# Prompt attention: beat-based schedule with lagged value products, logits issued one item ahead, the two sigmoids split, and a ten-slot weight ring

A Trainium2 kernel in raw Bass, reviewed for correctness before it was run.

## The reference

~~~python
import jax, jax.numpy as jnp
from jax import lax
import numpy as np
D_MODEL = 1024
BATCH = 1
SEQ = 2048
DEPTH = 2
DEC_BATCH = 8
DEC_SEQ = 4
PAST_LEN = 2048
PAGE_SIZE = 128
N_A_LAYERS = DEPTH // 2
N_B_LAYERS = DEPTH - N_A_LAYERS
GLA_HEADS = 4
GLA_DK = D_MODEL // 2
GLA_DV = D_MODEL
GLA_DK_HEAD = GLA_DK // GLA_HEADS
GLA_DV_HEAD = GLA_DV // GLA_HEADS
GLA_GATE_RANK = 16
GLA_TAU = 16.0
GLA_CHUNK = 64
SB_HEADS = 16
SB_HEAD_DIM = D_MODEL // SB_HEADS
SB_WIDTH = SB_HEADS * SB_HEAD_DIM
SB_BIAS_INIT = -7.0
Q_BLOCK = 128
RMS_EPS = 1e-6
kernel_name = "yoco_gla_stickbreaking_step"
def rmsnorm(x, g):
    xf = x.astype(jnp.float32)
    y = xf * lax.rsqrt(jnp.mean(xf * xf, axis=-1, keepdims=True) + RMS_EPS)
    return (y * g.astype(jnp.float32)).astype(x.dtype)
def gla_mixer(hn, s0, w_in, w_a2, b_a, g_head, w_out):
    Bn, T, _ = hn.shape
    f32 = jnp.float32
    proj = hn @ w_in
    q, k, v, g, lr = jnp.split(
        proj, [GLA_DK, 2 * GLA_DK, 2 * GLA_DK + GLA_DV, 2 * GLA_DK + 2 * GLA_DV], axis=-1)
    log_a = jax.nn.log_sigmoid((lr @ w_a2 + b_a).astype(f32)) / GLA_TAU
    L = min(GLA_CHUNK, T)
    nc = -(-T // L)
    pad = nc * L - T
    def chunks(a, dh):
        a = jnp.pad(a.astype(f32), ((0, 0), (0, pad), (0, 0)))
        return a.reshape(Bn, nc, L, GLA_HEADS, dh)
    qc = chunks(q, GLA_DK_HEAD) * (GLA_DK_HEAD ** -0.5)
    kc = chunks(k, GLA_DK_HEAD)
    vc = chunks(v, GLA_DV_HEAD)
    b = jnp.cumsum(chunks(log_a, GLA_DK_HEAD), axis=2)
    b_last = b[:, :, -1:]
    q_t = qc * jnp.exp(b)
    k_t = kc * jnp.exp(-b)
    k_e = kc * jnp.exp(b_last - b)
    causal = jnp.tril(jnp.ones((L, L), dtype=bool))
    p = jnp.einsum('bnihd,bnjhd->bnhij', q_t, k_t)
    p = jnp.where(causal, p, 0.0)
    o_intra = jnp.einsum('bnhij,bnjhe->bnihe', p, vc)
    ds = jnp.einsum('bnjhd,bnjhe->nbhde', k_e, vc)
    decay = jnp.exp(b_last[:, :, 0]).transpose(1, 0, 2, 3)
    def step(s, inp):
        d, dsn = inp
        return d[..., None] * s + dsn, s
    s_fin, s_entry = lax.scan(step, s0.astype(f32), (decay, ds))
    o_inter = jnp.einsum('bnihd,nbhde->bnihe', q_t, s_entry)
    o = (o_intra + o_inter).reshape(Bn, nc * L, GLA_HEADS, GLA_DV_HEAD)[:, :T]
    o = rmsnorm(o, g_head).reshape(Bn, T, GLA_DV) * jax.nn.silu(g.astype(f32))
    return o.astype(hn.dtype) @ w_out, s_fin.astype(s0.dtype)
def sb_block(q_blk, q_start, k, v, bias):
    qb = q_blk.shape[1]
    s_len = k.shape[1]
    q_pos = q_start + jnp.arange(qb)
    k_pos = jnp.arange(s_len)
    valid = k_pos[None, :] < q_pos[:, None]
    z = jnp.einsum('bqhd,bkhd->bhqk', q_blk, k) + bias[None, :, None, None]
    lneg = jnp.where(valid, jax.nn.log_sigmoid(-z), 0.0)
    suffix = lax.cumsum(lneg, axis=3, reverse=True) - lneg
    w = jnp.where(valid, jnp.exp(jax.nn.log_sigmoid(z) + suffix), 0.0)
    return jnp.einsum('bhqk,bkhd->bqhd', w, v)
def sb_attention(q, k, v, bias, q_offset):
    Bn, T, H, dh = q.shape
    qb = min(Q_BLOCK, T)
    nb = T // qb
    q_blocks = q.reshape(Bn, nb, qb, H, dh).transpose(1, 0, 2, 3, 4)
    starts = q_offset + qb * jnp.arange(nb, dtype=jnp.int32)
    bias = bias.astype(jnp.float32)
    out = lax.map(lambda a: sb_block(a[0], a[1], k, v, bias), (q_blocks, starts))
    return out.transpose(1, 0, 2, 3, 4).reshape(Bn, T, H, dh)
def run_trunk(x, s_init, past_k, past_v, pos0, g_norm_a, w_in_a, w_alpha2, b_alpha, g_head_a,
              w_out_a, g_kv, w_kv, g_norm_b, w_in_b, b_sb, w_out_b, g_final):
    Bn, T, _ = x.shape
    f32 = jnp.float32
    h = x
    new_s = []
    k_sh = v_sh = keys = vals = None
    for layer in range(DEPTH):
        if layer < N_A_LAYERS:
            i = layer
            out, s_new = gla_mixer(rmsnorm(h, g_norm_a[i]), s_init[i], w_in_a[i], w_alpha2[i],
                                   b_alpha[i], g_head_a[i], w_out_a[i])
            h = h + out
            new_s.append(s_new)
        else:
            if layer == N_A_LAYERS:
                kv = rmsnorm(h, g_kv) @ w_kv
                k_sh = kv[..., :SB_WIDTH].reshape(Bn, T, SB_HEADS, SB_HEAD_DIM)
                v_sh = kv[..., SB_WIDTH:].reshape(Bn, T, SB_HEADS, SB_HEAD_DIM)
                if past_k is None:
                    keys, vals = k_sh.astype(f32), v_sh.astype(f32)
                else:
                    keys = jnp.concatenate([past_k.astype(f32), k_sh.astype(f32)], axis=1)
                    vals = jnp.concatenate([past_v.astype(f32), v_sh.astype(f32)], axis=1)
            i = layer - N_A_LAYERS
            proj = rmsnorm(h, g_norm_b[i]) @ w_in_b[i]
            q = proj[..., :SB_WIDTH].reshape(Bn, T, SB_HEADS, SB_HEAD_DIM).astype(f32) * (SB_HEAD_DIM ** -0.5)
            gate = proj[..., SB_WIDTH:].astype(f32)
            o = sb_attention(q, keys, vals, b_sb[i], pos0).reshape(Bn, T, SB_WIDTH) * jax.nn.silu(gate)
            h = h + o.astype(h.dtype) @ w_out_b[i]
    return rmsnorm(h, g_final), jnp.stack(new_s), k_sh, v_sh
def setup_inputs(seed: int = 0) -> dict:
    key = jax.random.key(seed)
    ks = jax.random.split(key, 20)
    n_pages = PAST_LEN // PAGE_SIZE
    n_used = DEC_BATCH * n_pages
    n_phys = n_used + n_used // 4
    a_in = 2 * GLA_DK + 2 * GLA_DV + GLA_GATE_RANK
    nrm = jax.random.normal
    f32 = jnp.float32
    page_table = jax.random.permutation(ks[5], n_phys)[:n_used].reshape(DEC_BATCH, n_pages).astype(jnp.int32)
    return {
        "x_prompt": nrm(ks[0], (BATCH, SEQ, D_MODEL), f32),
        "x_sample": nrm(ks[1], (DEC_BATCH, DEC_SEQ, D_MODEL), f32),
        "state_gla": nrm(ks[2], (N_A_LAYERS, DEC_BATCH, GLA_HEADS, GLA_DK_HEAD, GLA_DV_HEAD), f32),
        "cache_k": nrm(ks[3], (n_phys, PAGE_SIZE, SB_HEADS, SB_HEAD_DIM), f32),
        "cache_v": nrm(ks[4], (n_phys, PAGE_SIZE, SB_HEADS, SB_HEAD_DIM), f32),
        "page_table": page_table,
        "g_norm_a": 1.0 + 0.05 * nrm(ks[6], (N_A_LAYERS, D_MODEL), f32),
        "w_in_a": nrm(ks[7], (N_A_LAYERS, D_MODEL, a_in), f32) * D_MODEL ** -0.5,
        "w_alpha2": nrm(ks[8], (N_A_LAYERS, GLA_GATE_RANK, GLA_DK), f32) * GLA_GATE_RANK ** -0.5,
        "b_alpha": 0.1 * nrm(ks[9], (N_A_LAYERS, GLA_DK), f32),
        "g_head_a": 1.0 + 0.05 * nrm(ks[10], (N_A_LAYERS, GLA_DV_HEAD), f32),
        "w_out_a": nrm(ks[11], (N_A_LAYERS, GLA_DV, D_MODEL), f32) * GLA_DV ** -0.5,
        "g_kv": 1.0 + 0.05 * nrm(ks[12], (D_MODEL,), f32),
        "w_kv": nrm(ks[13], (D_MODEL, 2 * SB_WIDTH), f32) * D_MODEL ** -0.5,
        "g_norm_b": 1.0 + 0.05 * nrm(ks[14], (N_B_LAYERS, D_MODEL), f32),
        "w_in_b": nrm(ks[15], (N_B_LAYERS, D_MODEL, 2 * SB_WIDTH), f32) * D_MODEL ** -0.5,
        "b_sb": SB_BIAS_INIT + 0.5 * nrm(ks[18], (N_B_LAYERS, SB_HEADS), f32),
        "w_out_b": nrm(ks[16], (N_B_LAYERS, SB_WIDTH, D_MODEL), f32) * SB_WIDTH ** -0.5,
        "g_final": 1.0 + 0.05 * nrm(ks[17], (D_MODEL,), f32),
    }
def reference(x_prompt, x_sample, state_gla, cache_k, cache_v, page_table, g_norm_a, w_in_a, w_alpha2,
              b_alpha, g_head_a, w_out_a, g_kv, w_kv, g_norm_b, w_in_b, b_sb, w_out_b, g_final):
    weights = (g_norm_a, w_in_a, w_alpha2, b_alpha, g_head_a, w_out_a, g_kv, w_kv, g_norm_b, w_in_b, b_sb,
               w_out_b, g_final)
    s_zero = jnp.zeros((N_A_LAYERS, x_prompt.shape[0], GLA_HEADS, GLA_DK_HEAD, GLA_DV_HEAD), x_prompt.dtype)
    y_prompt, state_gla_prompt, k_prompt, v_prompt = run_trunk(x_prompt, s_zero, None, None, 0, *weights)
    n_seq, n_pages = page_table.shape
    past_len = n_pages * cache_k.shape[1]
    past_k = cache_k[page_table].reshape(n_seq, past_len, SB_HEADS, SB_HEAD_DIM)
    past_v = cache_v[page_table].reshape(n_seq, past_len, SB_HEADS, SB_HEAD_DIM)
    y_sample, state_gla_sample, k_sample, v_sample = run_trunk(x_sample, state_gla, past_k, past_v, past_len, *weights)
    return (y_prompt, y_sample, state_gla_prompt, state_gla_sample, k_prompt, v_prompt, k_sample, v_sample)
_drawn_inputs = setup_inputs
def setup_inputs(seed=0):
    import zlib
    import numpy as np
    out = dict(_drawn_inputs(seed))
    spreads = {}
    factors = {'cache_k': 2.708, 'g_norm_b': 8.0, 'b_sb': 7.609}
    for name, (base, spread) in spreads.items():
        noise = np.random.default_rng([zlib.crc32(name.encode()), seed]).standard_normal(out[name].shape)
        drawn = base * np.exp(spread * noise) if base else spread * noise
        out[name] = __import__('jax').numpy.asarray(drawn.astype(out[name].dtype))
    for name, factor in factors.items():
        out[name] = (out[name] * factor).astype(out[name].dtype)
    return out
~~~

## The kernel before

This version passed the check below.

Parts that the change does not touch are left out, as marked.

~~~python
from contextlib import ExitStack
import numpy as np
import concourse.bass as bass
from concourse import mybir
ALU = mybir.AluOpType
ACT = mybir.ActivationFunctionType
F32 = mybir.dt.float32
F32R = mybir.dt.float32r
BF16 = mybir.dt.bfloat16
I32 = mybir.dt.int32
ds = bass.ds
P = 128
D = 1024
KD = D // P
SEQ = 2048
NSEQ, TSEQ = 8, 4
SMP = NSEQ * TSEQ
TOK = SEQ + SMP
SPAN = 416
NT = SEQ // P
BANK = 512
NCH = SEQ // BANK
GH, DK, DV = 4, 128, 256
RANK = 16
CHUNK = 64
NCK = SEQ // CHUNK
TAU = 16.0
NH, HD = 16, 64
PAIRS = NH // 2
PAGE = 128
EPS = 1e-6
MASKED = -1e30
def over_tiles(engine, step, skip_first=False):
    if not skip_first:
        step(0, 0, 0)
# ... lines 36 to 46 left out
class Scope:
# ... lines 48 to 50 left out
    def close(self):
        self.nc.clear_and_free_semaphores(self.used)
        self.nc.all_engine_barrier()
    def sb(self, name, shape, dt=F32):
        return self.stack.enter_context(self.nc.sbuf_tensor(f"{self.prefix}_{name}", shape, dt))
    def ps(self, name, shape, dt=F32):
        return self.stack.enter_context(self.nc.psum_tensor(f"{self.prefix}_{name}", shape, dt))
    def sem(self, name):
        sem = self.nc.alloc_semaphore(f"{self.prefix}_{name}")
# ... lines 60 to 79 left out
def normalise_project(nc, c, name, x_tile, job, tail):
    w_in, g, blocks, dst = job
    with ExitStack() as stack:
# ... lines 83 to 135 left out
        def _(act):
            def parts(t):
                n = rows_of(t)
                for u in (2 * t, 2 * t + 1):
                    act.wait_ge(turned, u + 1)
                    act.activation(x_hi[:, part(u), t * P:t * P + n],
                                   turned_ps[:, u % turn_ring, :].rearrange("p (k n) -> p k n", n=P)[:, :, 0:n],
                                   ACT.Copy).then_inc(x_hi_made, 1)
            act.wait_ge(eps_set, 1)
            for t in range(n_tiles):
                n, b = rows_of(t), t % 2
                act.wait_ge(h_in[t % h_ring], 16 * (t // h_ring + 1))
                if t >= 2:
                    act.wait_ge(turned, 2 * (t - 1))
                    act.wait_ge(rstd_made, t - 1)
                act.activation(xn[0:n, b, :], h[0:n, t % h_ring, :], ACT.Square,
# ... lines 152 to 206 left out
        def _(pe):
# ... lines 208 to 215 left out
            for t in range(n_tiles):
                n, b = rows_of(t), t % 2
                pe.wait_ge(xn_made, t + 1)
                for u in (2 * t, 2 * t + 1):
                    if u >= turn_ring:
                        pe.wait_ge(x_lo_made, u - turn_ring + 1)
                    for j in range(half):
                        k = (u % 2) * half + j
                        mm = pe.transpose(turned_ps[:, u % turn_ring, j * P:j * P + n], xn[0:n, b, k * P:(k + 1) * P],
                                          c.ident[0:n, 0:n])
                    mm.then_inc(turned, 1)
                for q in range(n_spans):
                    if tiles_of(q) == t:
# ... lines 229 to 249 left out
def project(nc, c, name, xnT, jobs):
    with ExitStack() as stack:
# ... lines 252 to 267 left out
        n_spans = len(spans)
        def over_blocks(engine, step, skip_first=False):
            done = 0
            for j, (_, _, blocks, _, _) in enumerate(jobs):
# ... lines 272 to 309 left out
        def _(dve):
            dve.wait_ge(gain_in, 16 * len(jobs))
            def step(j, jb, n, i, b, width):
                dve.wait_ge(w_in[b], 16 * i + 16)
# ... lines 314 to 357 left out
        def _(pool):
            def step(j, jb, n, i, b, width):
                pool.wait_ge(copied, n * n_spans + n_spans)
                pool.wait_ge(gain_in, 16 * len(jobs))
                _, _, _, dst, row = jobs[j]
                pool.dma_start(dst[ds(jb * P + row, width), :], out[0:width, b, :]).then_inc(stored[b], 16)
# ... lines 364 to 367 left out
def gla(nc, c, projT, w_alpha2, b_alpha, g_head, state_in, state_prompt, state_sample, o_out):
# ... lines 369 to 372 left out
    with ExitStack() as stack:
# ... lines 374 to 388 left out
        S = s.sb("S", [P, 4, DV])
# ... lines 390 to 461 left out
        START = -1
        ONE, TWO, FOUR = 1, 2, 4
        N_PREP, N_EXP = 8, 5
        STEPS = (((4, 1),), ((5, 1), (6, 1)), ((7, 1), (0, 2), (1, 2), (2, 2)), ((3, 2),))
        ROOTS, NORMS = (7, 11, 15, NT), (8, 12, NT, NT)
# ... lines 467 to 484 left out
        def _(sp):
            def span(h, u):
                at, n = u * BANK, span_size(u)
                sp.dma_start(qT[:, u, 0:n], projT[ds(h * DK + q_rows, DK), at:at + n]).then_inc(in_q[u], 16)
                sp.dma_start(kT[:, u, 0:n], projT[ds(h * DK + k_rows, DK), at:at + n]).then_inc(in_k[u], 16)
                for j, row, sem in ((2, g_rows, in_g[u]), (0, v_rows, in_v[u])):
                    sp.dma_start(vgT[:, u, j:j + 2, 0:n],
# ... lines 492 to 701 left out
        def _(dve):
# ... lines 703 to 705 left out
            def run(h, items):
# ... lines 707 to 753 left out
                for kind, off, *x in items:
# ... lines 755 to 786 left out
                    if k == 1:
# ... lines 788 to 791 left out
                        for i, (at, m) in enumerate(parts):
                            dve.wait_ge(logit_mm, h * 5 + (at_l + i + 1))
                            dve.tensor_scalar(logit[:, at:at + m], logit_ps[:, 0:m], bias[:, 0:1], None,
                                              ALU.add).then_inc(logit_cp, 1)
                        dve.wait_ge(logit_cp, h * 5 + (at_l + len(parts) + ONE))
                        dve.scalar_tensor_tensor(out=work[:, 0:n], in0=logit[:, 0:n], scalar=-1.0, in1=logit[:, 0:n],
                                                 op0=ALU.mult, op1=ALU.max).then_inc(prep, 1)
                    elif k == 3:
                        dve.wait_ge(expd, he + (e0 + 2))
                        dve.wait_ge(prep, hp + (p0 + 1))
                        dve.scalar_tensor_tensor(out=logit[:, 0:n], in0=logit[:, 0:n], scalar=0.0, in1=work[:, 0:n],
                                                 op0=ALU.min, op1=ALU.subtract).then_inc(prep, 1)
                        dve.wait_ge(prep, hp + (p0 + 2))
                        dve.tensor_tensor_scan(b_sum[:, 0:n], keep[:, 0:n], logit[:, 0:n], 0.0, ALU.mult,
# ... lines 806 to 815 left out
                    elif k == 6:
                        dve.wait_ge(in_q[u], loads)
                        dve.wait_ge(expd, he + (e0 + 3))
                        dve.scalar_tensor_tensor(out=qT[:, u, 0:n], in0=qT[:, u, 0:n], scalar=scale, in1=work[:, 0:n],
                                                 op0=ALU.mult, op1=ALU.mult).then_inc(prep, 1)
                        dve.wait_ge(in_k[u], loads)
                        dve.tensor_tensor(ktT[:, u, 0:n], kT[:, u, 0:n], logit[:, 0:n], ALU.mult).then_inc(prep, 1)
                        dve.wait_ge(expd, he + (e0 + 4))
# ... lines 824 to 829 left out
            over_heads(dve, run)
def out_project(nc, c, name, o_in, transposed, w_out, residual, h_out, xnT=None, gain=None, y_out=None):
    with ExitStack() as stack:
        s = Scope(nc, stack, name)
# ... lines 834 to 910 left out
        def _(dve):
# ... lines 912 to 938 left out
            def copy_x(t, i, b):
# ... lines 940 to 943 left out
                dve.tensor_scalar(xT[:, b, :, 0:n], t_ps[:, :].rearrange("p (k n) -> p k n", n=P)[:, :, 0:n],
                                  1.0, None, ALU.mult).then_inc(x_copied, 1)
            def step(t, i, b):
                n = rows_of(t)
# ... lines 948 to 970 left out
        def _(pe):
            def turn(t, i, b):
                n = rows_of(t)
                pe.wait_ge(o_in_sem[b], 16 * i + 16)
# ... lines 975 to 987 left out
            def products(t, i, b):
# ... lines 989 to 992 left out
                for j in range(D // BANK):
                    for k in range(KD):
                        if by_part and j == 0:
                            pe.wait_ge(w_lo_made, k + 1)
                        for w, x in ((w_hi, oT_hi), (w_lo, oT_hi), (w_hi, oT_lo)):
                            mm = pe.matmul(y_ps[:, b, j * BANK:(j + 1) * BANK], x[:, b, k, :],
                                           w[:, k, j * BANK:(j + 1) * BANK],
                                           start=(k == 0 and w is w_hi and x is oT_hi),
                                           stop=(k == KD - 1 and x is oT_lo))
                mm.then_inc(y_made, 1)
            def step(t, i, b):
                if not transposed:
                    turn(t, i, b)
                if from_tile(t, 1):
                    products(t - 1, lagged(i, b), 1 - b)
                if xnT is not None and from_tile(t, 2):
                    turn_x(t - 2, i - 1, b)
            over_tiles(pe, step)
            products(NT, NT // 2, 0)
            if xnT is not None:
                turn_x(NT - 1, NT // 2 - 1, 1)
                turn_x(NT, NT // 2, 0)
        @block.gpsimd
        def _(pool):
            def step(t, i, b):
                n = rows_of(t)
                if h_out is not None:
                    pool.wait_ge(h_made, t + 1)
                    pool.wait_ge(eps_set, 1)
                    pool.dma_start(h_out(t), h[0:n, b, :]).then_inc(h_stored[b], 16)
                pool.wait_ge(x_copied if xnT is not None else xn_made, t + 1)
                pool.wait_ge(eps_set, 1)
                if xnT is not None:
                    pool.dma_start(xnT.rearrange("(k p) n -> p k n", p=P)[:, :, ds(t * P, n)],
                                   xT[:, b, :, 0:n]).then_inc(x_stored[b], 16)
                else:
                    pool.dma_start(y_out(t), xn[0:n, b, :]).then_inc(x_stored[b], 16)
            over_tiles(pool, step)
            for stored in ([h_stored] if h_out is not None else []) + [x_stored]:
                pool.wait_ge(stored[0], 16 * (NT // 2 + 1))
                pool.wait_ge(stored[1], 16 * (NT // 2))
PHASES = ("first", "below", "middle", "above", "rest")
def logit_steps(phase):
    spans = {
        "first": [(t, 0, (t + 1) * P, False) for t in range(0, 4)]
        + [(t, 1024, (t + 1) * P, False) for t in range(8, 12)],
        "below": [(t, 0, 1024, True) for t in range(8, 12)],
        "middle": [(t, 0, (t + 1) * P, False) for t in range(4, 8)],
        "above": [(t, 1024, (t + 1) * P, False) for t in range(12, 16)],
        "rest": [(t, 0, 1024, True) for t in range(12, 16)],
    }[phase]
    return [(t, h, lo, hi, carried) for t, lo, hi, carried in spans for h in range(2)]
def value_steps(phase):
    return {
        "first": [(0, j) for j in range(3, -1, -1)] + [(2, j) for j in range(11, 7, -1)],
        "below": [(2, j) for j in range(7, -1, -1)],
        "middle": [(1, j) for j in range(7, -1, -1)],
        "above": [(3, j) for j in range(15, 7, -1)],
        "rest": [(3, j) for j in range(7, -1, -1)],
    }[phase]
def attention_schedule():
    phases = [(pair, phase) for pair in range(PAIRS) for phase in PHASES]
    order = [("z", 0, "first", *x) for x in logit_steps("first")]
    order += [("turn", 0, m) for m in range(4)] + [("silu", 0, 0), ("silu", 0, 2)]
    pending = None
    for n in range(1, len(phases) + 1):
        made = [("z", *phases[n], *x) for x in logit_steps(phases[n][1])] if n < len(phases) else []
        pair, phase = phases[n - 1]
        values = [("a", pair, phase, *x) for x in value_steps(phase)]
        lead, done = 3 * len(made) // 8, 0
        for i, z in enumerate(made + [None]):
            if z is not None:
                order.append(z)
            if z is None:
                want = len(values)
            elif i < lead:
                want = 0
            else:
                want = len(values) * (i + 1 - lead) // (len(made) - lead)
            for a in values[done:want]:
                order.append(a)
                if pending:
                    order.append(pending)
                    _, p, g = pending
                    if g in (0, 2):
                        order.append(("silu", p, g + 1))
                    elif p + 1 < PAIRS:
                        order.append(("silu", p + 1, g - 1))
                    pending = None
                if a[3:] in ((0, 0), (1, 0), (2, 0), (3, 0)):
                    pending = ("gate", pair, a[3])
                if pair + 1 < PAIRS and phase in ("middle", "above") and a[4] % 4 == 2:
                    m = (0 if phase == "middle" else 2) + (0 if a[4] % 8 > 4 else 1)
                    order.append(("turn", pair + 1, m))
            done = want
    order.append(pending)
    return order
def prompt_attention(nc, c, projT, b_sb, k_out, v_out, oT):
    k_rows, v_rows, q_rows, g_rows = 0, D, 2 * D, 3 * D
    order = attention_schedule()
    z_items = [x for x in order if x[0] == "z"]
    a_items = [x for x in order if x[0] == "a"]
    ring_items = [x for x in order if x[0] in ("a", "turn")]
    gates = [x[1:] for x in order if x[0] == "gate"]
    z_no = {x: n for n, x in enumerate(z_items)}
    a_no = {x: n for n, x in enumerate(a_items)}
    ring_no = {x: n for n, x in enumerate(ring_items)}
    gate_no = {x: n for n, x in enumerate(gates)}
    silu_no = {x[1:]: n for n, x in enumerate(x for x in order if x[0] == "silu")}
    assert [x[1:] for x in order if x[0] == "silu"] == gates
    def phase_no(pair, phase):
        return len(PHASES) * pair + PHASES.index(phase)
    z_end = {phase_no(x[1], x[2]): n + 1 for n, x in enumerate(z_items)}
    ring_end = {phase_no(x[1], x[2]): n + 1 for n, x in enumerate(ring_items) if x[0] == "a"}
    value_end = {x[1]: n + 1 for n, x in enumerate(a_items)}
    turn_end = {x[1]: n + 1 for n, x in enumerate(ring_items) if x[0] == "turn"}
    def ends_above(x):
        return x[5] == 1024
    products, weights, saved = [0], [0], [0]
    for _, _, _, t, h, lo, hi, carried in z_items:
        products.append(products[-1] + (2 if hi - lo > BANK else 1))
        weights.append(weights[-1] + (2 if carried else 1))
        saved.append(saved[-1] + (1 if lo else 0))
    save_no = {}
    for n, x in enumerate(z_items):
        if ends_above(x):
            save_no[x[1], x[3], x[4]] = saved[n] + 1
    made_for = {}
    for n, x in enumerate(z_items):
        made_for[phase_no(x[1], x[2]), x[3] // 4] = weights[n + 1]
    n_rest = 4
    with ExitStack() as stack:
        s = Scope(nc, stack, "att")
        k2 = s.sb("k2", [P, 2, 2, SEQ])
        q2 = s.sb("q2", [P, NCH, 2, BANK])
        raw_k, raw_v = s.sb("raw_k", [P, SEQ]), s.sb("raw_v", [P, SEQ])
        k_tok, v_tok = s.sb("k_tok", [P, NT, P]), s.sb("v_tok", [P, 2, NT, P])
        raw_g, silu, out = (s.sb(n, [P, 2, BANK]) for n in ("raw_g", "silu", "out"))
        w = s.sb("w", [P, 2, 2, 4, 1024])
        rest = s.sb("rest", [P, n_rest, 1024 + 1])
        carry = s.sb("carry", [P, 8])
        wT = s.sb("wT", [P, 2, 2, BANK])
        bias = s.sb("bias", [P, 2, NH])
        z_ps = s.ps("z", [P, 2, 1024])
        wT_ps = s.ps("wT_acc", [P, 2, BANK])
        o_ps, zero = s.ps("o_acc", [P, BANK]), s.ps("zero", [P, BANK])
        bias_in, setup = s.sem("bias_in"), s.sem("setup")
        in_k, in_q, in_raw_k, in_raw_v, in_g = s.sems("in_k", 2), s.sems("in_q", NCH), s.sem("in_raw_k"), s.sem("in_raw_v"), \
            s.sems("in_g", 2)
        kv_stored, out_stored = s.sem("kv_stored"), s.sems("out_stored", 2)
        turned, copied = s.sems("turned", 2), s.sems("copied", 2)
        z_made, pass_made, sig_made, scanned, carry_saved, w_made, valued, gated, gate_sig, silu_made = (s.sem(n) for n in (
            "z_made", "pass_made", "sig_made", "scanned", "carry_saved", "w_made", "valued", "gated", "gate_sig", "silu_made"))
        block = stack.enter_context(nc.Block())
        def weight(pair, phase, h, t, at, size):
            at += BANK if phase == "first" and t >= 8 else 0
            return w[:, phase_no(pair, phase) % 2, h, t % 4, at:at + size]
        def carry_of(t, h):
            return carry[:, 2 * (t % 4) + h:2 * (t % 4) + h + 1]
        @block.sync
        def _(sp):
            def load_k(pair):
                for h in range(2):
                    row = k_rows + pair * P + h * HD
                    for half in range(2):
                        sp.dma_start(k2[half * HD:(half + 1) * HD, pair % 2, h, :], projT[row:row + HD, 0:SEQ]
                                     ).then_inc(in_k[pair % 2], 16)
            def load_q(pair, g):
                for h in range(2):
                    row = q_rows + pair * P + h * HD
                    for half in range(2):
                        sp.dma_start(q2[half * HD:(half + 1) * HD, g, h, :],
                                     projT[row:row + HD, g * BANK:(g + 1) * BANK]).then_inc(in_q[g], 16)
            def load_raw(pair):
                for dst, row, sem in ((raw_k, k_rows, in_raw_k), (raw_v, v_rows, in_raw_v)):
                    sp.dma_start(dst[:, :], projT[row + pair * P:row + (pair + 1) * P, 0:SEQ]).then_inc(sem, 16)
            def load_gate(n):
                pair, g = gates[n]
                row = g_rows + pair * P
                sp.dma_start(raw_g[:, n % 2, :], projT[row:row + P, g * BANK:(g + 1) * BANK]).then_inc(in_g[n % 2], 16)
# ... lines 1173 to 1182 left out
            for kind, pair, *x in order:
                if kind == "z":
                    phase, t, h, lo, hi, _ = x
                    n = z_no[(kind, pair, *x)]
                    if n + 1 == z_end[phase_no(pair, phase)]:
                        sp.wait_ge(z_made, products[n + 1])
                        if phase != "above" and pair + 1 < PAIRS:
                            load_q(pair + 1, {"first": 0, "below": 2, "middle": 1, "rest": 3}[phase])
# ... lines 1191 to 1199 left out
                elif kind == "gate":
                    n = gate_no[(pair, x[0])]
                    sp.wait_ge(gated, n + 1)
                    sp.dma_start(oT[pair * P:(pair + 1) * P, x[0] * BANK:(x[0] + 1) * BANK], out[:, n % 2, :]
                                 ).then_inc(out_stored[n % 2], 16)
                    if n + 2 < len(gates):
                        load_gate(n + 2)
            sp.wait_ge(kv_stored, 32 * PAIRS)
            for b in range(2):
                sp.wait_ge(out_stored[b], 16 * (len(gates) // 2))
        @block.tensor
        def _(pe):
            def turn_weights(pair, phase, g, j):
                first_tile = max(4 * g, j)
                at = (j - 8 if phase in ("first", "above") and g >= 2 else j) * P
                ring = ring_no[("a", pair, phase, g, j)]
                pe.wait_ge(w_made, made_for[phase_no(pair, phase), g])
                for h in range(2):
                    pe.wait_ge(copied[h], ring)
                    for t in range(first_tile, 4 * g + 4):
                        mm = pe.transpose(wT_ps[:, h, (t % 4) * P:(t % 4 + 1) * P],
                                          weight(pair, phase, h, t, at, P), c.ident[:, :])
                    mm.then_inc(turned[h], 1)
            def multiply_values(pair, phase, g, j):
                item = ("a", pair, phase, g, j)
                lo, n = max(0, j - 4 * g) * P, a_no[item]
                if j == 4 * g + 3:
                    pe.wait_ge(gated, gate_no[(pair, g)])
                for h in range(2):
                    pe.wait_ge(copied[h], ring_no[item] + 1)
                if j == 4 * g + 3:
                    pe.wait_ge(copied[1], turn_end[pair])
                for h in range(2):
                    pe.matmul(o_ps[h * HD:(h + 1) * HD, lo:BANK], v_tok[:, pair % 2, j, h * HD:(h + 1) * HD],
                              wT[:, h, n % 2, lo:BANK], start=(j == 4 * g + 3), stop=(j == 0),
                              skip_group_check=True).then_inc(valued, 1)
            behind = None
            for kind, pair, *x in order:
                if kind == "z":
                    phase, t, h, lo, hi, carried = x
                    n = z_no[(kind, pair, *x)]
                    pe.wait_ge(in_k[pair % 2], 64 * (pair // 2 + 1))
                    pe.wait_ge(in_q[t // 4], 64 * (pair + 1))
                    if n >= 2:
                        pe.wait_ge(sig_made, n - 1)
                    size = hi - lo
                    if not carried:
                        pe.matmul(z_ps[:, n % 2, size - P:size], c.ident_bf[:, :], c.diag_mask[:, :], start=True,
                                  stop=False, skip_group_check=True)
                    for half, at in enumerate(range(0, size, BANK)):
                        rows, end = slice(half * HD, (half + 1) * HD), min(at + BANK, size)
                        pe.matmul(z_ps[:, n % 2, at:end], q2[rows, t // 4, h, (t % 4) * P:(t % 4 + 1) * P],
                                  k2[rows, pair % 2, h, lo + at:lo + end], start=carried or end < size, stop=True,
                                  skip_group_check=True).then_inc(z_made, 1)
                elif kind == "turn":
                    m, = x
                    ring = ring_no[(kind, pair, m)]
                    for e, (src, sem) in enumerate(((raw_k, in_raw_k), (raw_v, in_raw_v))):
                        pe.wait_ge(sem, 16 * (pair + 1))
                        pe.wait_ge(copied[e], ring)
                        for j in range(4):
                            mm = pe.transpose(wT_ps[:, e, j * P:(j + 1) * P], src[:, (4 * m + j) * P:(4 * m + j + 1) * P],
                                              c.ident[:, :])
                        mm.then_inc(turned[e], 1)
                elif kind == "a":
                    turn_weights(pair, *x)
                    if behind:
                        multiply_values(*behind)
                    behind = (pair, *x)
            multiply_values(*behind)
        @block.scalar
        def _(act):
            act.wait_ge(setup, 3)
            for kind, pair, *x in order:
                if kind == "z":
                    phase, t, h, lo, hi, carried = x
                    n, size, head = z_no[(kind, pair, *x)], hi - lo, 2 * pair + h
                    if n >= n_rest:
                        act.wait_ge(w_made, weights[n - n_rest + 1])
                        if saved[n - n_rest + 1]:
                            act.wait_ge(carry_saved, saved[n - n_rest + 1])
                    act.wait_ge(z_made, products[n + 1])
                    act.activation(rest[:, n % n_rest, 1024 - size:1024], z_ps[:, n % 2, 0:size], ACT.Sigmoid,
                                   bias=bias[:, 1, head:head + 1], scale=-HD ** -0.5).then_inc(pass_made, 1)
                    if phase_no(pair, phase) >= 2:
                        act.wait_ge(turned[h], ring_end[phase_no(pair, phase) - 2])
                    act.activation(weight(pair, phase, h, t, 0, size), z_ps[:, n % 2, 0:size], ACT.Sigmoid,
                                   bias=bias[:, 0, head:head + 1], scale=HD ** -0.5).then_inc(sig_made, 1)
                elif kind == "turn":
                    m, = x
                    act.wait_ge(turned[0], ring_no[(kind, pair, m)] + 1)
                    if m == 0 and pair:
                        act.wait_ge(kv_stored, 32 * pair)
                    act.activation(k_tok[:, 4 * m:4 * m + 4, :], wT_ps[:, 0, :].rearrange("p (t n) -> p t n", n=P),
                                   ACT.Copy).then_inc(copied[0], 1)
                elif kind == "a":
                    phase, g, j = x
                    n, lo = a_no[(kind, pair, *x)], max(0, j - 4 * g) * P
                    act.wait_ge(turned[0], ring_no[(kind, pair, *x)] + 1)
                    if n >= 2:
                        act.wait_ge(valued, 2 * (n - 1))
                    act.activation(wT[:, 0, n % 2, lo:BANK], wT_ps[:, 0, lo:BANK], ACT.Copy).then_inc(copied[0], 1)
                elif kind == "silu":
                    n = silu_no[(pair, x[0])]
                    act.wait_ge(in_g[n % 2], 16 * (n // 2 + 1))
                    if n >= 2:
                        act.wait_ge(gated, n - 1)
                    act.activation(silu[:, n % 2, :], raw_g[:, n % 2, :], ACT.Sigmoid).then_inc(gate_sig, 1)
        @block.vector
        def _(dve):
            dve.memset(zero[:, 0:1], 0.0).then_inc(setup, 1)
            dve.memset(rest[:, :, 1024:], 1.0).then_inc(setup, 1)
            dve.wait_ge(bias_in, 16)
            dve.tensor_scalar(bias[:, 1, :], bias[:, 0, :], -1.0, None, ALU.mult).then_inc(setup, 1)
            dve.wait_ge(setup, 3)
            for kind, pair, *x in order:
                if kind == "z":
                    phase, t, h, lo, hi, carried = x
                    n, size = z_no[(kind, pair, *x)], hi - lo
                    dve.wait_ge(pass_made, n + 1)
                    if carried:
# ... lines 1321 to 1325 left out
                elif kind == "turn":
                    m, = x
                    dve.wait_ge(turned[1], ring_no[(kind, pair, m)] + 1)
                    if m == 0 and pair >= 2:
                        dve.wait_ge(kv_stored, 32 * (pair - 1))
# ... lines 1331 to 1333 left out
                elif kind == "a":
                    phase, g, j = x
                    n, lo = a_no[(kind, pair, *x)], max(0, j - 4 * g) * P
                    dve.wait_ge(turned[1], ring_no[(kind, pair, *x)] + 1)
                    if n >= 2:
                        dve.wait_ge(valued, 2 * (n - 1))
                    dve.tensor_copy(wT[:, 1, n % 2, lo:BANK], wT_ps[:, 1, lo:BANK]).then_inc(copied[1], 1)
                elif kind == "gate":
                    n = gate_no[(pair, x[0])]
# ... lines 1343 to 1345 left out
                    if n >= 2:
                        dve.wait_ge(out_stored[n % 2], 16 * (n // 2))
                    dve.tensor_tensor(out[:, n % 2, :], o_ps[:, :], silu[:, n % 2, :], ALU.mult).then_inc(gated, 1)
        @block.gpsimd
        def _(pool):
            for kind, pair, *x in order:
                if kind == "z":
                    phase, t, h, lo, hi, carried = x
                    n, size = z_no[(kind, pair, *x)], hi - lo
                    passed = rest[:, n % n_rest, 1024 - size:1024]
                    pool.wait_ge(sig_made, n + 1)
                    if carried:
                        these = weight(pair, phase, h, t, size - 1, 1)
                        pool.tensor_tensor(these, these, carry_of(t, h), ALU.mult).then_inc(w_made, 1)
                    pool.wait_ge(scanned, n + 1)
                    these = weight(pair, phase, h, t, 0, size - 1)
                    pool.tensor_tensor(these, these, passed[:, 1:size], ALU.mult).then_inc(w_made, 1)
                    if lo:
                        pool.tensor_copy(carry_of(t, h), passed[:, 0:1]).then_inc(carry_saved, 1)
# ... lines 1365 to 1369 left out
def sample_attention(nc, c, projT, b_sb, cache_k, cache_v, page_table, k_out, v_out, oT):
# ... lines 1371 to 1383 left out
    with ExitStack() as stack:
# ... lines 1385 to 1391 left out
        mask_dram = nc.dram_tensor("mask_dram", (TSEQ, NSEQ * SMP), BF16).ap()
# ... lines 1393 to 1436 left out
        with nc.Block() as block:
# ... lines 1438 to 1473 left out
            def _(dve):
# ... lines 1475 to 1478 left out
                dve.wait_ge(once, 48)
                dve.tensor_scalar(bias[:, 1:2], bias[:, 0:1], -1.0, None, ALU.mult).then_inc(setup, 1)
                dve.wait_ge(setup, 2)
                for n in range(4):
# ... lines 1483 to 1485 left out
                dve.wait_ge(setup, 3)
                dve.tensor_tensor(silu[:, :, :], silu[:, :, :], newT[:, 3 * blocks:, :], ALU.mult).then_inc(setup, 1)
            @block.scalar
            def _(act):
                act.wait_ge(once, 48)
                act.wait_ge(setup, 2)
                act.activation(silu[:, :, :], newT[:, 3 * blocks:, :], ACT.Sigmoid).then_inc(setup, 1)
            @block.tensor
            def _(pe):
# ... lines 1495 to 1518 left out
        def _(pe):
            def turn_keys(n):
# ... lines 1521 to 1527 left out
                mm.then_inc(k_turned, 1)
            def logits(q, n):
                at = q * n_w + n
                if at >= 2:
# ... lines 1532 to 1541 left out
                for m in range(half):
                    for col in range(4):
                        seq, h = col // 2, col % 2
                        keys = newT[:, h * half + m, :] if n == 0 else kT[:, (n - 1) % 2, seq, h * half + m, :]
                        mm = pe.matmul(z_ps[col * tile_rows:(col + 1) * tile_rows, at % 2, 0:size_of(n)],
                                       q_rows[:, q % 2, h, m * rows + seq * tile_rows:m * rows + (seq + 1) * tile_rows],
                                       keys, start=(n > 0 and m == 0), stop=(m == half - 1), skip_group_check=True)
                mm.then_inc(z_made, 1)
            def turn_weights(q, n):
                at = q * n_w + n
# ... lines 1552 to 1557 left out
                mm.then_inc(w_turned, 1)
            def values(q, n, p):
                at, m = q * n_w + n, (n - 1) * per_group + 2 * p
                if p == 0:
# ... lines 1562 to 1608 left out
        def _(act):
            def copy_keys(n):
                act.wait_ge(k_turned, n + 1)
                g, m = n // per_group, n % per_group
                if m == 0 and g >= 2:
                    act.wait_ge(z_made, logits_of(g - 2))
                act.activation(kT[:, g % 2, m % 2, 0:half, m // 2 * P:(m // 2 + 1) * P],
                               kT_ps[:, n % 2, 0:BANK].rearrange("p (h n) -> p h n", n=P),
                               ACT.Copy).then_inc(act_copied, 1)
            def sigmoid(q, n):
                at, size, key = q * n_w + n, size_of(n), start_of(n)
                act.wait_ge(z_made, at + 1)
                if at >= 2:
                    act.wait_ge(scanned, at - 1)
                if q >= 1:
                    act.wait_ge(w_turned, at - n_w + 1)
                act.activation(pass_on[:, at % 2, 0:size], z_ps[:, at % 2, 0:size], ACT.Sigmoid, bias=bias[:, 1:2],
                               scale=-HD ** -0.5).then_inc(pass_made, 1)
                act.activation(w[:, key:key + size], z_ps[:, at % 2, 0:size], ACT.Sigmoid, bias=bias[:, 0:1],
                               scale=HD ** -0.5).then_inc(sigmoids, 1)
            def copy_weights(q, n):
                at, m = q * n_w + n, 1 if n == 0 else 4
# ... lines 1631 to 1652 left out
        def _(dve):
            def copy_keys(n):
                dve.wait_ge(k_turned, n + 1)
                g, m = n // per_group, n % per_group
                if m == 0 and g >= 2:
                    dve.wait_ge(z_made, logits_of(g - 2))
                dve.tensor_copy(kT[:, g % 2, m % 2, half:blocks, m // 2 * P:(m // 2 + 1) * P],
                                kT_ps[:, n % 2, BANK:D].rearrange("p (h n) -> p h n", n=P)).then_inc(dve_copied, 1)
            def queries(q):
                if q >= 2:
                    dve.wait_ge(z_made, (q - 1) * n_w)
                for h in range(2):
                    for e in range(2):
# ... lines 1666 to 1671 left out
            def weights(q, n):
# ... lines 1673 to 1681 left out
                dve.tensor_tensor(w[:, key:key + size], w[:, key:key + size], rest[:, key + 1:key + size + 1],
                                  ALU.mult).then_inc(w_made, 1)
            def gate(q):
                cols, slot = slice(q * 2 * TSEQ, (q + 1) * 2 * TSEQ), (q + 1) * n_w % 2
                dve.wait_ge(folded, q + 1)
                dve.tensor_tensor(out[:, :, cols],
                                  z_ps[:, slot, 256:256 + blocks * 2 * TSEQ].rearrange("p (h n) -> p h n", h=blocks),
                                  silu[:, :, cols], ALU.mult).then_inc(gated, 1)
            queries(0)
            for m in range(per_group):
# ... lines 1692 to 1708 left out
def trunk(nc, x_prompt, x_sample, state_gla, cache_k, cache_v, page_table, g_norm_a, w_in_a, w_alpha2, b_alpha,
          g_head_a, w_out_a, g_kv, w_kv, g_norm_b, w_in_b, b_sb, w_out_b, g_final, y_prompt, y_sample,
          state_prompt, state_sample, k_prompt, v_prompt, k_sample, v_sample):
    def rows(a):
        return a.rearrange("a b d -> (a b) d")
    def tile_of(prompt, sample):
# ... lines 1715 to 1717 left out
    xnT, oT = (nc.dram_tensor(n, (D, TOK), F32).ap() for n in ("xnT", "oT"))
    o_gla, h_mid = (nc.dram_tensor(n, (TOK, D), F32).ap() for n in ("o_gla", "h_mid"))
    proj_a = nc.dram_tensor("proj_a", (w_in_a.shape[2], TOK), F32).ap()
    proj_b = nc.dram_tensor("proj_b", (4 * D, TOK), F32).ap()
# ... lines 1722 to 1740 left out
INPUTS = ("x_prompt", "x_sample", "state_gla", "cache_k", "cache_v", "page_table", "g_norm_a", "w_in_a", "w_alpha2",
          "b_alpha", "g_head_a", "w_out_a", "g_kv", "w_kv", "g_norm_b", "w_in_b", "b_sb", "w_out_b", "g_final")
OUTPUTS = (("y_prompt", (1, SEQ, D)), ("y_sample", (NSEQ, TSEQ, D)), ("state_gla_prompt", (1, 1, GH, DK, DV)),
           ("state_gla_sample", (1, NSEQ, GH, DK, DV)), ("k_prompt", (1, SEQ, NH, HD)), ("v_prompt", (1, SEQ, NH, HD)),
           ("k_sample", (NSEQ, TSEQ, NH, HD)), ("v_sample", (NSEQ, TSEQ, NH, HD)))
def kernel(**inputs):
# ... lines 1747 to 1750 left out
    for name in INPUTS:
        a = np.ascontiguousarray(inputs[name])
        arrays[f"in_{name}"] = a
        args.append(nc.dram_tensor(f"in_{name}", a.shape, mybir.dt.from_np(a.dtype), kind="ExternalInput").ap())
    for name, shape in OUTPUTS:
        args.append(nc.dram_tensor(f"out_{name}", shape, F32, kind="ExternalOutput").ap())
# ... lines 1757 to 1760 left out
~~~

## The change

The prompt attention's work list is rebuilt as a run of even beats. Each beat has one or two logit items and one value step that trails its logits by `LAG` beats, with gates, silus and transposes placed beside them. The tensor engine issues the logits of item n+1 at item n, so that the scalar engine always has a product waiting. The second sigmoid becomes its own "sig" item, so a value copy can run between the two, and `w` becomes a ring of `SLOTS` tile slots in place of two phase halves so that the values can trail further behind.

~~~diff
--- before.py
+++ after.py
@@ -1030,8 +1030,10 @@
             over_tiles(pool, step)
             for stored in ([h_stored] if h_out is not None else []) + [x_stored]:
                 pool.wait_ge(stored[0], 16 * (NT // 2 + 1))
                 pool.wait_ge(stored[1], 16 * (NT // 2))
+LAG = 11
+SLOTS = 10
 PHASES = ("first", "below", "middle", "above", "rest")
 def logit_steps(phase):
     spans = {
         "first": [(t, 0, (t + 1) * P, False) for t in range(0, 4)]
@@ -1051,42 +1053,37 @@
         "rest": [(3, j) for j in range(7, -1, -1)],
     }[phase]
 def attention_schedule():
     phases = [(pair, phase) for pair in range(PAIRS) for phase in PHASES]
-    order = [("z", 0, "first", *x) for x in logit_steps("first")]
-    order += [("turn", 0, m) for m in range(4)] + [("silu", 0, 0), ("silu", 0, 2)]
-    pending = None
-    for n in range(1, len(phases) + 1):
-        made = [("z", *phases[n], *x) for x in logit_steps(phases[n][1])] if n < len(phases) else []
-        pair, phase = phases[n - 1]
-        values = [("a", pair, phase, *x) for x in value_steps(phase)]
-        lead, done = 3 * len(made) // 8, 0
-        for i, z in enumerate(made + [None]):
-            if z is not None:
-                order.append(z)
-            if z is None:
-                want = len(values)
-            elif i < lead:
-                want = 0
-            else:
-                want = len(values) * (i + 1 - lead) // (len(made) - lead)
-            for a in values[done:want]:
-                order.append(a)
-                if pending:
-                    order.append(pending)
-                    _, p, g = pending
-                    if g in (0, 2):
-                        order.append(("silu", p, g + 1))
-                    elif p + 1 < PAIRS:
-                        order.append(("silu", p + 1, g - 1))
-                    pending = None
-                if a[3:] in ((0, 0), (1, 0), (2, 0), (3, 0)):
-                    pending = ("gate", pair, a[3])
-                if pair + 1 < PAIRS and phase in ("middle", "above") and a[4] % 4 == 2:
-                    m = (0 if phase == "middle" else 2) + (0 if a[4] % 8 > 4 else 1)
-                    order.append(("turn", pair + 1, m))
-            done = want
-    order.append(pending)
+    z_beats = []
+    for x in phases:
+        made = [("z", *x, *y) for y in logit_steps(x[1])]
+        z_beats += [made[len(made) * i // 8:len(made) * (i + 1) // 8] for i in range(8)]
+    values = [("a", *x, *y) for x in phases for y in value_steps(x[1])]
+    beside = {}
+    def put(beat, item):
+        beside.setdefault(beat, []).append(item)
+    gates = []
+    for n, (_, pair, _, g, j) in enumerate(values):
+        if j == 0:
+            put(n + LAG + 1, ("gate", pair, g))
+            gates.append((n + LAG + 1, pair, g))
+    for n, (_, pair, g) in enumerate(gates):
+        put(gates[n - 2][0] + 4 if n >= 2 else 5 + 2 * n, ("silu", pair, g))
+    for pair in range(PAIRS):
+        for m in range(4):
+            put(4 + m if pair == 0 else 40 * (pair - 1) + LAG + 1 + 2 * m, ("turn", pair, m))
+    order = []
+    for beat in range(len(values) + LAG + 2):
+        these = z_beats[beat] if beat < len(z_beats) else []
+        for z in these:
+            order.append(z)
+            if z is these[-1] and 0 <= beat - LAG < len(values):
+                order.append(values[beat - LAG])
+            order.append(("sig", *z[1:]))
+        if not these and 0 <= beat - LAG < len(values):
+            order.append(values[beat - LAG])
+        order += beside.get(beat, [])
     return order
 def prompt_attention(nc, c, projT, b_sb, k_out, v_out, oT):
     k_rows, v_rows, q_rows, g_rows = 0, D, 2 * D, 3 * D
     order = attention_schedule()
@@ -1127,9 +1124,9 @@
         q2 = s.sb("q2", [P, NCH, 2, BANK])
         raw_k, raw_v = s.sb("raw_k", [P, SEQ]), s.sb("raw_v", [P, SEQ])
         k_tok, v_tok = s.sb("k_tok", [P, NT, P]), s.sb("v_tok", [P, 2, NT, P])
         raw_g, silu, out = (s.sb(n, [P, 2, BANK]) for n in ("raw_g", "silu", "out"))
-        w = s.sb("w", [P, 2, 2, 4, 1024])
+        w = s.sb("w", [P, SLOTS, 2, 1024])
         rest = s.sb("rest", [P, n_rest, 1024 + 1])
         carry = s.sb("carry", [P, 8])
         wT = s.sb("wT", [P, 2, 2, BANK])
         bias = s.sb("bias", [P, 2, NH])
@@ -1145,9 +1142,9 @@
             "z_made", "pass_made", "sig_made", "scanned", "carry_saved", "w_made", "valued", "gated", "gate_sig", "silu_made"))
         block = stack.enter_context(nc.Block())
         def weight(pair, phase, h, t, at, size):
             at += BANK if phase == "first" and t >= 8 else 0
-            return w[:, phase_no(pair, phase) % 2, h, t % 4, at:at + size]
+            return w[:, (4 * phase_no(pair, phase) + t % 4) % SLOTS, h, at:at + size]
         def carry_of(t, h):
             return carry[:, 2 * (t % 4) + h:2 * (t % 4) + h + 1]
         @block.sync
         def _(sp):
@@ -1232,26 +1229,30 @@
                 for h in range(2):
                     pe.matmul(o_ps[h * HD:(h + 1) * HD, lo:BANK], v_tok[:, pair % 2, j, h * HD:(h + 1) * HD],
                               wT[:, h, n % 2, lo:BANK], start=(j == 4 * g + 3), stop=(j == 0),
                               skip_group_check=True).then_inc(valued, 1)
+            def logits(n):
+                _, pair, phase, t, h, lo, hi, carried = z_items[n]
+                pe.wait_ge(in_k[pair % 2], 64 * (pair // 2 + 1))
+                pe.wait_ge(in_q[t // 4], 64 * (pair + 1))
+                if n >= 2:
+                    pe.wait_ge(sig_made, n - 1)
+                size = hi - lo
+                if not carried:
+                    pe.matmul(z_ps[:, n % 2, size - P:size], c.ident_bf[:, :], c.diag_mask[:, :], start=True,
+                              stop=False, skip_group_check=True)
+                for half, at in enumerate(range(0, size, BANK)):
+                    rows, end = slice(half * HD, (half + 1) * HD), min(at + BANK, size)
+                    pe.matmul(z_ps[:, n % 2, at:end], q2[rows, t // 4, h, (t % 4) * P:(t % 4 + 1) * P],
+                              k2[rows, pair % 2, h, lo + at:lo + end], start=carried or end < size, stop=True,
+                              skip_group_check=True).then_inc(z_made, 1)
             behind = None
+            logits(0)
             for kind, pair, *x in order:
                 if kind == "z":
-                    phase, t, h, lo, hi, carried = x
                     n = z_no[(kind, pair, *x)]
-                    pe.wait_ge(in_k[pair % 2], 64 * (pair // 2 + 1))
-                    pe.wait_ge(in_q[t // 4], 64 * (pair + 1))
-                    if n >= 2:
-                        pe.wait_ge(sig_made, n - 1)
-                    size = hi - lo
-                    if not carried:
-                        pe.matmul(z_ps[:, n % 2, size - P:size], c.ident_bf[:, :], c.diag_mask[:, :], start=True,
-                                  stop=False, skip_group_check=True)
-                    for half, at in enumerate(range(0, size, BANK)):
-                        rows, end = slice(half * HD, (half + 1) * HD), min(at + BANK, size)
-                        pe.matmul(z_ps[:, n % 2, at:end], q2[rows, t // 4, h, (t % 4) * P:(t % 4 + 1) * P],
-                                  k2[rows, pair % 2, h, lo + at:lo + end], start=carried or end < size, stop=True,
-                                  skip_group_check=True).then_inc(z_made, 1)
+                    if n + 1 < len(z_items):
+                        logits(n + 1)
                 elif kind == "turn":
                     m, = x
                     ring = ring_no[(kind, pair, m)]
                     for e, (src, sem) in enumerate(((raw_k, in_raw_k), (raw_v, in_raw_v))):
@@ -1280,10 +1281,14 @@
                             act.wait_ge(carry_saved, saved[n - n_rest + 1])
                     act.wait_ge(z_made, products[n + 1])
                     act.activation(rest[:, n % n_rest, 1024 - size:1024], z_ps[:, n % 2, 0:size], ACT.Sigmoid,
                                    bias=bias[:, 1, head:head + 1], scale=-HD ** -0.5).then_inc(pass_made, 1)
-                    if phase_no(pair, phase) >= 2:
-                        act.wait_ge(turned[h], ring_end[phase_no(pair, phase) - 2])
+                elif kind == "sig":
+                    phase, t, h, lo, hi, carried = x
+                    n, size, head = z_no[("z", pair, *x)], hi - lo, 2 * pair + h
+                    used = (4 * phase_no(pair, phase) + t % 4 - SLOTS) // 4
+                    if used >= 0:
+                        act.wait_ge(turned[h], ring_end[used])
                     act.activation(weight(pair, phase, h, t, 0, size), z_ps[:, n % 2, 0:size], ACT.Sigmoid,
                                    bias=bias[:, 0, head:head + 1], scale=HD ** -0.5).then_inc(sig_made, 1)
                 elif kind == "turn":
                     m, = x
~~~

## The check

The check is the build for the chip, then a run in the instruction-level simulator with its race detector on. The run must end, and the outputs must be finite and agree with the reference within bounds. The ways it can end:

A. it passes
B. a data race: two accesses to the same memory (SBUF, PSUM or DRAM) that nothing orders, a PSUM bank conflict among them
C. a semaphore race: a wait that different increments can meet, or an increment or clear that is not ordered with a wait and can change what the wait sees
D. deadlock or hang: instructions wait on each other for ever, whether the build finds the cycle, the simulator stops, or the run times out
E. NaN or inf turns up in an output or on the way
F. wrong values: finite, but they differ from the reference by more than the check allows
G. a read of memory that was never written or still holds another tile's data, or an access out of bounds
H. the build refuses the kernel: no space, an operand or instruction that the hardware rules do not allow, or a check of the builder such as low-precision accumulation
I. the chip stops the program with an error

## The review, before the run

**Counts.** `value_steps` gives 8 values per phase, so 40 per pair and 320 in all. `z_beats` gives 8 beats per phase: two logit items per beat in "first" (16 items) and one elsewhere (8 items). Phase p has its logits at beats 8p to 8p+7. Its values sit at beats 8p+11 to 8p+18.

**Weight ring `w`.** ACT writes it in "sig", Pool multiplies in place, and PE reads it in `turn_weights`.
- The slot is `(4 * phase_no + t % 4) % SLOTS`, so its previous owner is phase `(4p + t%4 - 10) // 4`. That is p-3 for t%4 of 0 or 1, and p-2 for 2 or 3.
- `act.wait_ge(turned[h], ring_end[used])` names the right phase. PE is in order and waits on `w_made` first, so reuse is free of races.
- "first" puts tiles 8 to 11 at offset `BANK` of the same slots, which does not overlap tiles 0 to 3.

**Can that wait always be met?** Phase p-2's last value is at beat 8(p-2)+18 = 8p+2.
- In a one-item-per-beat phase, t%4 = 2 comes at beat 8p+4, after that value. This is safe.
- In "first", t = 2 comes at beat 8p+2, the same beat as that value. This needs tracing.

Take p = 5 (pair 1, "first"), beat 42. `made[4:6]` is (t2,h0) and (t2,h1), items 52 and 53 (16 + 4·8 = 48 earlier items, plus 4). `values[42 - 11]` is value 31, the last of phase 3. The value is appended only when `z is these[-1]`, so the order is z52, sig52, z53, a31, sig53.
- ACT at sig52: `used = (20 + 2 - 10) // 4 = 3`. It waits for `turned[0] >= ring_end[3]`, which is met only by the transposes of a31.
- PE at z52 runs `logits(53)`, which needs `sig_made >= 52`. This is met.
- PE at z53 runs `logits(54)`. `pe.wait_ge(sig_made, n - 1)` needs 53, which is sig52 done.
- a31 comes after z53 in PE's stream.

PE therefore waits for sig52, and ACT's sig52 waits for a transpose that PE issues only after that wait. No other engine increments `sig_made` or `turned[0]`, so the cycle is closed and timing cannot avoid it. Without the look-ahead, z53 would need only `sig_made >= 52` and PE would reach a31. This is the place that deserves the least trust.

**Before beat 42.** Phase 2's t%4 = 2 waits for phase 0's last value (beat 18) at beat 20. Phases 3 and 4 have the same two-beat margin. In phase 5, t = 0 and 1 need only phase 2, which ended at beat 34. Nothing blocks earlier.

**Other suspicions.**
- `z_ps`: `logits(n)` waits until sig n-2 is done, and the pass sigmoid of n-2 precedes that on ACT. Safe.
- ACT's value copy between z and sig: PE reaches that value after `logits(n+1)`, which needs only sig n-1. Safe.
- `rest`: the four-deep ring is still guarded by `weights[n - n_rest + 1]` and `carry_saved`. Safe.
- `wT` and `wT_ps`: `copied`, `turned` and `valued` follow the new order through `ring_no` and `a_no`. Safe.
- `v_tok`: turns of pair p start at beat 40(p-1)+12. Pair p-2's last product is issued at beat 40(p-1)+11. Safe in PE order.
- Gates and silus: gate beats are 15, 27, 35, 51, 55 and so on. Silu n comes four beats after gate n-2, and the order assertion holds. Safe.
- `q2`: the next pair's spans load at earlier phase ends, so the look-ahead finds them requested. Safe.
- SBUF: the attention tensors come to 209,072 bytes per partition, with `w` at 81,920. The Trainium skill's SBUF page puts about 208 KiB (212,992) in reach, which leaves about 3.9 KB for the constants. This is tight but plausible.
- Numerics: the arithmetic is unchanged.

Chances: A 0.04, B 0.03, C 0.02, D 0.83, E 0.005, F 0.015, G 0.01, H 0.045, I 0.005.

Forecast: D

## The result

The version deadlocked.

~~~text
DeadlockException: Deadlock detected!
simulate(): machine quiescent with 13 timeline(s) still parked — deadlock:
  core 0 I-13901: parked on SemWait { wait: SyncWait { sync_type: semaphore, id: 117, ant_name: Some("att_turned0"), wait_mode: sem_ge_imm, wait_value: Some(40), wait_reg: None }, receive_overhead_ns: 8 }
  core 0 I-13904: parked on DeviceAcquire { device: Engine { engine: Activation, component: WAIT_STAGE }, role: OTHER, parts: DeviceParts { mask: 65535, mode: 0 } }
  core 0 I-17137: parked on SemWait { wait: SyncWait { sync_type: semaphore, id: 122, ant_name: Some("att_pass_made"), wait_mode: sem_ge_imm, wait_value: Some(54), wait_reg: None }, receive_overhead_ns: 7 }
  core 0 I-17139: parked on DeviceAcquire { device: Engine { engine: DVE, component: WAIT_STAGE }, role: OTHER, parts: DeviceParts { mask: 65535, mode: 0 } }
  core 0 I-19154: parked on SemWait { wait: SyncWait { sync_type: semaphore, id: 123, ant_name: Some("att_sig_made"), wait_mode: sem_ge_imm, wait_value: Some(53), wait_reg: None }, receive_overhead_ns: 8 }
  core 0 I-6320: parked on SemWait { wait: SyncWait { sync_type: semaphore, id: 121, ant_name: Some("att_z_made"), wait_mode: sem_ge_imm, wait_value: Some(96), wait_reg: None }, receive_overhead_ns: 0 }
  core 0 I-7398: parked on DeviceAcquire { device: Engine { engine: PE, component: WAIT_STAGE }, role: OTHER, parts: DeviceParts { mask: 65535, mode: 0 } }
  core 0 I-7398: parked on SemWait { wait: SyncWait { sync_type: semaphore, id: 123, ant_name: Some("att_sig_made"), wait_mode: sem_ge_imm, wait_value: Some(53), wait_reg: None }, receive_overhead_ns: 29 }
  core 0 I-7399: parked on DeviceAcquire { device: Engine { engine: PE, component: WAIT_STAGE }, role: OTHER, parts: DeviceParts { mask: 65535, mode: 0 } }
  core 0 I-7401: parked on DeviceAcquire { device: Engine { engine: PE, component: WAIT_STAGE }, role: OTHER, parts: DeviceParts { mask: 65535, mode: 0 } }
  Core 0: ACT waits for PE, PE waits for ACT.
  The program has branches, so an instruction said to be still to come may never run.
  Core 0: ACT is stuck at I-13901 (Activation, kernel.py:1291): att_turned0 (Sem117) is 39 and must be >= 40. PE I-7405 (Matmult, kernel.py:1217) would add 1, but comes 6 instructions after I-7398, where PE is stuck; 312 more instructions would add to it.
  Core 0: PE is stuck at I-7398 (Matmult, kernel.py:1241): att_sig_made (Sem123) is 52 and must be >= 53. ACT I-13901 (Activation, kernel.py:1291) would add 1, but ACT is stuck at it; 331 more instructions would add to it.
[cut]
~~~

## The repair

A later version passed the same check. Against the failing version:

~~~diff
--- before.py
+++ after.py
@@ -1030,20 +1030,19 @@
             over_tiles(pool, step)
             for stored in ([h_stored] if h_out is not None else []) + [x_stored]:
                 pool.wait_ge(stored[0], 16 * (NT // 2 + 1))
                 pool.wait_ge(stored[1], 16 * (NT // 2))
 LAG = 11
 SLOTS = 10
 PHASES = ("first", "below", "middle", "above", "rest")
 def logit_steps(phase):
     spans = {
-        "first": [(t, 0, (t + 1) * P, False) for t in range(0, 4)]
-        + [(t, 1024, (t + 1) * P, False) for t in range(8, 12)],
+        "first": [x for t in range(4) for x in ((t, 0, (t + 1) * P, False), (t + 8, 1024, (t + 9) * P, False))],
         "below": [(t, 0, 1024, True) for t in range(8, 12)],
         "middle": [(t, 0, (t + 1) * P, False) for t in range(4, 8)],
         "above": [(t, 1024, (t + 1) * P, False) for t in range(12, 16)],
         "rest": [(t, 0, 1024, True) for t in range(12, 16)],
     }[phase]
     return [(t, h, lo, hi, carried) for t, lo, hi, carried in spans for h in range(2)]
 def value_steps(phase):
     return {
         "first": [(0, j) for j in range(3, -1, -1)] + [(2, j) for j in range(11, 7, -1)],
~~~

## Why

**The lines.** Four choices combine.
- `SLOTS = 10` with `used = (4 * phase_no(pair, phase) + t % 4 - SLOTS) // 4` makes tiles with t%4 of 2 or 3 in phase p wait for the end of phase p-2.
- `LAG = 11` puts that phase's last value step at beat 8(p-2) + 7 + 11 = 8p + 2.
- `logit_steps("first")` lists t = 0, 1, 2, 3 before 8 to 11, and "first" has two items per beat. Tile 2 therefore also falls on beat 8p + 2.
- `logits(n + 1)` at item n makes PE wait for one more second sigmoid before it goes on.

**The numbers.** Take phase 5, the "first" of pair 1, at beat 42. Phases 0 to 4 hold 16 + 4·8 = 48 logit items, so tile 2 gives items 52 (h = 0) and 53 (h = 1). The value of that beat is number 31, the last of phase 3. It stands behind four turns of pair 0 and four of pair 1 in `ring_no`, so `ring_end[3]` is 8 + 32 = 40. `attention_schedule` emits z52, sig52, z53, value 31, sig53.

**Code order.** On ACT, sig52 stands before z53, the copy for value 31, and sig53. On PE, z52 runs `logits(53)`, then z53 runs `logits(54)`, and then value 31 runs `turn_weights`.

**Who waits for whom.** ACT at sig52 waits with `act.wait_ge(turned[h], ring_end[used])` for 40. Only the transposes of value 31 bring that count, and PE issues them after `logits(54)`. PE in `logits(54)` waits with `pe.wait_ge(sig_made, n - 1)` for 53, which sig52 would give. The tool prints the same two ends: "att_turned0 (Sem117) is 39 and must be >= 40" and "att_sig_made (Sem123) is 52 and must be >= 53". It adds that the missing PE instruction "comes 6 instructions after I-7398, where PE is stuck".

The other waits are victims. `att_pass_made` at 54 fits DVE waiting for item 53's first sigmoid, and the `att_sig_made` wait of I-19154 at 53 fits Pool at item 52. `att_z_made` at 96 is the product count at the end of phase 5 (80 for pair 0 plus 16), where SP waits.

**Why the earlier version did not hang.** There, phase n-2's values were all emitted before phase n's logits began, so its wait on `ring_end[phase_no(pair, phase) - 2]` always pointed backwards in the order.

**The repair.** Its one code change is the "first" entry of `logit_steps`, which now lists 0, 8, 1, 9, 2, 10, 3, 11. Beat 8p + 2 now carries tile 1, whose slot belonged to phase p-3, finished at beat 8p - 6. Tile 2 moves to beat 8p + 4, two beats after the value it needs, the same margin as in the one-item phases. `LAG`, `SLOTS`, the look-ahead and every wait stay as they were. This cures the cycle; no check is weakened.

**What is not settled.** By the same arithmetic the "first" of every later pair would have closed the same cycle; the run stopped before any of them. Dropping the look-ahead would also break this cycle, since z53 would then need only 52; not run. The tool text is cut at the end, but both links of the cycle are printed.

## On a chip

The chip would hang as well: the two waits form a cycle in program order, so no timing frees them. The Trainium skill's page on debugging hangs lists unsatisfiable semaphore waits among the kernel-level causes, and its TensorE page says that only weight loads are pulled ahead while matmuls stay in program order, so PE could not reach value 31 early. No run on a chip is shown.

## The review in hindsight

The forecast was right, and it named the cycle that the tool printed: item 52's second sigmoid, `logits(54)`, value 31, and the 52 against 53 on `sig_made`.

The deciding step was not to stop at the wait naming the right phase. The review went on to ask "Can that wait always be met?" and set the beat of the freeing value (8p + 2) against the beat of the waiting tile. In one-item phases the wait had two beats of margin. In "first" the two fell on one beat, so the order inside that beat was written out for ACT and PE.

The `ring_end[3]` count of 40 was left uncomputed, but the argument did not need it. The items it marked safe are consistent with the later version passing, since that version changed only the order of logits within "first". The doubt about space was closed by the failing run itself, which got past the build and into the simulator.

## What to carry to other kernels

When a ring's length is not a whole number of phases, or work is made to lag, place each reuse wait and the step that frees the slot on one schedule, for every phase shape. A phase with two items per beat uses up margin that a phase with one item keeps. When an engine also runs one item ahead, redo that check with the extra wait included: a freeing step that follows the look-ahead in the same beat can sit behind the very increment it is needed for. A wait that names the right count speaks to the order of the reuse, not to whether the count can be reached.
